# A change to a kernel

A Trainium2 kernel in raw Bass. Each change is traced through the code before it is run; then its result is given, and at the end why.

## The inputs

From the reference program:

~~~python
D_MODEL = 1024
BATCH = 1
SEQ = 512
DEPTH = 1
MEM_TOKENS = 256
D_FF = 2816
NORM_EPS = 1e-6
GDN_HEADS = 4
GDN_HEAD_DIM = 128
GDN_WIDTH = GDN_HEADS * GDN_HEAD_DIM
GDN_CONV = 4
GDN_CHUNK = 64
MOBA_HEADS = 4
MOBA_HEAD_DIM = 64
MOBA_WIDTH = MOBA_HEADS * MOBA_HEAD_DIM
MOBA_BLOCK = 256
MOBA_TOPK = 3
MOBA_Q_BLOCK = 128
MEM_HEADS = 4
MEM_HEAD_DIM = 64
MEM_WIDTH = MEM_HEADS * MEM_HEAD_DIM
D_MIX = GDN_WIDTH + MOBA_WIDTH + MEM_WIDTH
IN_SPLITS = (GDN_WIDTH, GDN_WIDTH, GDN_WIDTH, GDN_WIDTH, GDN_HEADS, GDN_HEADS,
             MOBA_WIDTH, MOBA_WIDTH, MOBA_WIDTH, MEM_WIDTH)
kernel_name = "hymba_gdn_moba_macaron_layer"
_drawn_inputs = setup_inputs
def setup_inputs(seed: int = 0) -> dict:
    key = jax.random.key(seed)
    ks = jax.random.split(key, 24)
    f32 = jnp.float32
    L = DEPTH
    d_in = sum(IN_SPLITS)
    def dense(k, fan_in, fan_out):
        return jax.random.normal(k, (L, fan_in, fan_out), f32) * fan_in ** -0.5
    def gain(k, n):
        return 1.0 + 0.02 * jax.random.normal(k, (L, n), f32)
    dt = jnp.exp(jax.random.uniform(ks[8], (L, GDN_HEADS), f32, math.log(1e-3), math.log(1e-1)))
    return {
        "x": jax.random.normal(ks[0], (BATCH, SEQ, D_MODEL), f32),
        "mem": jax.random.normal(ks[1], (BATCH, MEM_TOKENS, D_MODEL), f32),
        "ffn1_norm": gain(ks[2], D_MODEL),
        "ffn1_w_gate": dense(ks[3], D_MODEL, D_FF),
        "ffn1_w_up": dense(ks[4], D_MODEL, D_FF),
        "ffn1_w_down": dense(ks[5], D_FF, D_MODEL),
        "mix_norm": gain(ks[6], D_MODEL),
        "w_in": dense(ks[7], D_MODEL, d_in),
        "gdn_conv_w": jax.random.normal(ks[9], (L, GDN_CONV, 3 * GDN_WIDTH), f32) * GDN_CONV ** -0.5,
        "gdn_a_log": jnp.log(jax.random.uniform(ks[10], (L, GDN_HEADS), f32, 1.0, 16.0)),
        "gdn_dt_bias": dt + jnp.log(-jnp.expm1(-dt)),
        "gdn_out_norm": gain(ks[11], GDN_HEAD_DIM),
        "moba_q_norm": gain(ks[12], MOBA_HEAD_DIM),
        "moba_k_norm": gain(ks[13], MOBA_HEAD_DIM),
        "mem_norm": gain(ks[14], D_MODEL),
        "w_mem_kv": dense(ks[15], D_MODEL, 2 * MEM_WIDTH),
        "mem_q_norm": gain(ks[16], MEM_HEAD_DIM),
        "mem_k_norm": gain(ks[17], MEM_HEAD_DIM),
        "w_out": dense(ks[18], D_MIX, D_MODEL),
        "ffn2_norm": gain(ks[19], D_MODEL),
        "ffn2_w_gate": dense(ks[20], D_MODEL, D_FF),
        "ffn2_w_up": dense(ks[21], D_MODEL, D_FF),
        "ffn2_w_down": dense(ks[22], D_FF, D_MODEL),
    }
def setup_inputs(seed=0):
    import zlib
    import numpy as np
    out = dict(_drawn_inputs(seed))
    spreads = {}
    factors = {'ffn1_norm': 5.773,
     'mix_norm': 4.022,
     'gdn_out_norm': 20.352,
     'moba_q_norm': 196.241,
     'moba_k_norm': 144.86,
     'mem_norm': 32.981,
     'mem_q_norm': 27.458,
     'mem_k_norm': 33.616,
     'ffn2_norm': 34.517}
    for name, (base, spread) in spreads.items():
        noise = np.random.default_rng([zlib.crc32(name.encode()), seed]).standard_normal(out[name].shape)
        drawn = base * np.exp(spread * noise) if base else spread * noise
        out[name] = __import__('jax').numpy.asarray(drawn.astype(out[name].dtype))
    for name, factor in factors.items():
        out[name] = (out[name] * factor).astype(out[name].dtype)
    return out
~~~

## The kernel

This version passes the check below. Parts that the changes do not touch are left out, as marked.

~~~python
from contextlib import ExitStack
import concourse.bass as bass
from concourse import mybir
F32 = mybir.dt.float32
F32R = mybir.dt.float32r
ALU = mybir.AluOpType
ACT = mybir.ActivationFunctionType
AX = mybir.AxisListType
P = 128
T = 512
NC_ = T // P
D = 1024
KD = D // P
M = 256
MC = M // P
FG = 2816 // 256
H = 4
DH = 64
EPS = 1e-6
SCALE = DH ** -0.5
LEVELS = 7
SLOPES = [2.0 ** (-8.0 * (h + 1) / H) for h in range(H)]
# ... lines 23 to 48 left out
C_ID, C_UP, C_ONE, C_NEG, C_LEV = 0, P, 2 * P, 3 * P, 4 * P
# ... lines 50 to 62 left out
def build(nc, stream, fast_stream, x_in, mem_in, ab_in, small_in, const_in, out):
    with ExitStack() as ctx:
# ... lines 65 to 68 left out
        def place(name, shape, dt=F32, at=None):
# ... lines 70 to 99 left out
        ratt, _, _ = place("ratt", [P, 6, NC_, 2])
# ... lines 101 to 106 left out
        rowmax, _, _ = place("rowmax", [P, 4])
        negmax, _, _ = place("negmax", [P, 4])
# ... lines 109 to 117 left out
        mv, _, _ = place("mv", [P, NC_, M])
        ck, _, _ = place("ck", [P, 2, M])
        cv, _, _ = place("cv", [P, MC, M])
# ... lines 121 to 143 left out
        mem_prob = [place(f"mem_prob{i}", [P, M], at=(spare if i < 2 else xt_at + two + one) + i % 2 * M * 4)[0]
# ... lines 145 to 157 left out
        memx, _, nxt = place("memx", [P, KD, M], at=kt_at)
        memhi, _, nxt = place("memhi", [P, KD, M], F32R, at=nxt)
        memlo, _, nxt = place("memlo", [P, KD, M], F32R, at=nxt)
        memsq, _, _ = place("memsq", [P, KD, M], at=cq_at)
        warm, _, _ = place("warm", [P, T], F32R, at=mid)
        msum, _, _ = place("msum", [P, M], at=at_at + 3 * M * 4)
        p6_at = nxt2
        mksq, _, nxt2 = place("mksq", [P, 2, M], at=nxt2)
        ck_rows, _, _ = place("ck_rows", [P, MC, M], at=spare)
# ... lines 167 to 185 left out
        psum = [ctx.enter_context(nc.psum_tensor(f"bank{i}", [P, T], F32)) for i in range(8)]
        ident, upper = cst[:, C_ID:C_ID + P], cst[:, C_UP:C_UP + P]
        ones, negmask = cst[:, C_ONE:C_ONE + P], cst[:, C_NEG:C_NEG + P]
# ... lines 189 to 191 left out
        def over_heads(ap):
            return ap.unsqueeze(1).broadcast_to([P, H, DH])
# ... lines 194 to 200 left out
        def product(q, r):
            return slice(M + P * r + DH * q, M + P * r + DH * q + DH)
        def y_out(j, q):
            return slice(P * j + DH * q, P * j + DH * q + DH)
        def s_out(j, q):
            return slice(M + P * j + DH * q, M + P * j + DH * q + DH)
        def step(bank):
            return psum[bank][:, M:T].rearrange("p (j q t) -> p j q t", j=2, q=2)
# ... lines 209 to 264 left out
        dve_chain = sem("dve_chain")
# ... lines 266 to 285 left out
        gates_ready, rqk_ready, ratt_ready = sem("gates_ready"), sem("rqk_ready"), sem("ratt_ready")
# ... lines 287 to 295 left out
        s_ps, nm_ready, exp_done, pr_ready, pt_ps, pt_sb, pv_done, yb_hi, yb_lo = (
            sem(n) for n in ("s_ps", "nm_ready", "exp_done", "pr_ready", "pt_ps", "pt_sb", "pv_done",
# ... lines 298 to 321 left out
        SCORE_BANKS, TURN_BANKS = (2, 3), (7, 0)
# ... lines 323 to 401 left out
        def _(pool):
# ... lines 403 to 440 left out
            def masks(pair, l):
# ... lines 442 to 449 left out
                mask = level(l).unsqueeze(1).broadcast_to([P, 2 * H, DH])
# ... lines 451 to 477 left out
        def _(act):
# ... lines 479 to 504 left out
            def x_high(stage, gain, d):
                A.activation(x_hi[stage][:, d, :], x[:, d, :], ACT.Copy, scale=col(gain + d)).then_inc(a_hi, 1)
# ... lines 507 to 524 left out
            A.activation(gain_qk[:, 0:1], col(S_MQ), ACT.Copy, scale=col(S_MK)).then_inc(gain_ready, 1)
            A.activation(gain_qk[:, 1:2], col(S_CQ), ACT.Copy, scale=col(S_CK)).then_inc(gain_ready, 1)
            for i in range(2):
                act.wait_ge(mem_sems[i], 16)
                for k in range(4 * i, 4 * i + 4):
                    A.activation(memhi[:, k, :], memx[:, k, :], ACT.Copy, scale=col(S_GMEM + k)).then_inc(mem_hi, 1)
# ... lines 531 to 543 left out
            for c in range(MC):
                A.activation(ck_rows[:, c, :], psum[4 + c][:, 0:M], ACT.Copy).then_inc(ck_raw, 1)
                A.activation(mksq[:, c, :], psum[4 + c][:, 0:M], ACT.Square).then_inc(ck_sq, 1)
# ... lines 547 to 678 left out
                t_high(f, T_4)
                pieces_high(f, 0, 5, 3)
                hidden_high(f, 2)
            ffn_start(0)
            ffn_bodies(0)
            weight_hi(U_IN)
            def qk_square(q):
                act.wait_ge(qkv_ready, q + 1)
                if q == 4:
                    act.wait_ge(qk_turned, 1)
                A.activation(sqk[:, q % 4, :], qkv[:, q, :], ACT.Square).then_inc(sqk_ready, 1)
            def qk_row_copy(g):
                act.wait_ge(qk_rows, g + 1)
                A.activation(sqk[:, 0, :], psum[6][:], ACT.Copy).then_inc(qk_row_sb, 1)
            x_parts(1, S_GM, lambda d: act.wait_ge(x_added, KD * (FG - 1) + d + 1))
            weight_hi(U_IN + 1)
            for n in range(6):
                if n != 1:
                    weight_hi(U_IN + n + 2)
                if n == 0:
                    sqrt(1, NC_)
                    sqrt(2, MC)
                    sqrt(3, 4 * MC)
                for q in (2 * n, 2 * n + 1):
                    act.wait_ge(conv_done, q + 1)
                    A.activation(qkv[:, q, :], psum[CONV_BANKS[q % 2]][:], ACT.Silu).then_inc(qkv_ready, 1)
                    if q == 1:
                        weight_hi(U_IN + 3)
                    if q < 4:
                        qk_square(q)
                    elif q == 5:
                        qk_row_copy(0)
                    elif q == 7:
                        for t in (5, 6, 7, 4):
                            qk_square(t)
                    elif q == 9:
                        qk_row_copy(1)
            def square(i):
                src = (cq, mq, mk)[i // 2][:, i % 2, :]
                act.wait_ge(p_evac, 16 + i + 1)
                if i >= 4:
                    act.wait_ge(sqa_used, i - 3)
                A.activation(sqa[:, i % 4, :], src, ACT.Square).then_inc(sqa_ready, 1)
            def att_row_copy():
                act.wait_ge(att_summed, 1)
                A.activation(sqa[:, 2, :], psum[7][:], ACT.Copy).then_inc(att_row_sb, 1)
            def prep_decay(c):
                g = PREP_BANKS[c][0]
                act.wait_ge(dpre, c + 1)
                A.activation(decs[c][:], decs[c][:], ACT.Exp).then_inc(dexp, 1)
                A.activation(heads(g), heads(g), ACT.Exp).then_inc(eg_ready, 1)
            def prep_keys(c):
                act.wait_ge(prep_ps[3], c + 1)
                for h in range(H):
                    A.activation(kt[:, c, h, :], heads(PREP_BANKS[c][1])[:, h, :], ACT.Copy,
                                 scale=gcol(G_ET, h, c)).then_inc(kt_ready, 1)
            def prep_values(c):
                act.wait_ge(prep_ps[4], c + 1)
                for h in range(H):
                    A.activation(qkv[:, 8 + h, c * P:(c + 1) * P], heads(PREP_BANKS[c][2])[:, h, :],
                                 ACT.Copy, scale=gcol(G_IRK, h, c)).then_inc(bv_ready, 1)
            def level_copy(pair, l):
                act.wait_ge(y_ps, n_y(pair, l) + 1)
                if l < LAST:
                    for e in range(2):
                        A.activation(ty[pair][:, :, M + P * e:M + P * (e + 1)],
                                     psum[Y_BANKS[e]][:, 0:M].rearrange("p (j t) -> p j t", j=2),
                                     ACT.Copy).then_inc(y_sb, 1)
                    A.activation(ty[pair][:, :, 0:M], psum[T_BANK][:, :].rearrange("p (j t) -> p j t", j=2),
                                 ACT.Copy).then_inc(y_sb, 1)
                else:
                    y = ty[pair][half[1], :, :].rearrange("p j t -> p (j t)")[:, 0:T]
                    A.activation(y, psum[Y_BANKS[0]][half[1], :], ACT.Copy).then_inc(y_sb, 1)
                    for r in reversed(half):
                        A.activation(xt[r, 2 * pair:2 * pair + 2, :, r], pairs_of(T_BANK)[r, :, :, :],
                                     ACT.Copy).then_inc(y_sb, 1)
            def mem_weights(p, e):
                c, t = divmod(p, 2)
                a = 2 * p + e
                act.wait_ge(nm_ready, a + 1)
# ... lines 759 to 765 stand in the diff
                A.activation(mem_ptr[:], psum[TURN_BANKS[0]][:, :].rearrange("p (e b t) -> p e b t", e=2, b=MC),
                             ACT.Copy).then_inc(pt_sb, 1)
            def weights(p, e):
                c, t = divmod(p, 2)
                w = P * (c + 1)
                a = 2 * (NM + p) + e
                act.wait_ge(nm_ready, a + 1)
                act.wait_ge(pr_ready, a - 3)
                A.activation(prob[a % 4][:, 0:w], prob[a % 4][:, 0:w], ACT.Exp, bias=negmax[:, a % 4:a % 4 + 1],
                             scale=SLOPES[2 * t + e], accum_out=rowsum[:, a % 4:a % 4 + 1]).then_inc(exp_done, 1)
            def copy_both(p):
                n = p // 2 + 1
                act.wait_ge(pt_ps, n_turn(p) + 1)
                A.activation(ptr[p % 2][:, :, 0:n, :], psum[TURN_BANKS[0]][:, 0:2 * n * P].rearrange(
                    "p (e b t) -> p e b t", e=2, b=n), ACT.Copy).then_inc(pt_sb, 1)
            def copy(p, e):
                n = p // 2 + 1
                act.wait_ge(pt_ps, n_turn(p) + e + 1)
                A.activation(ptr[p % 2][:, e, 0:n, :], heads(TURN_BANKS[e])[:, 0:n, :], ACT.Copy).then_inc(pt_sb, 1)
            def result(p):
                c, t = divmod(p, 2)
                act.wait_ge(pv_done, NM + p + 1)
                A.activation(ahi[:, 4 + t, c * P:(c + 1) * P], psum[TURN_BANKS[0]][:, 0:P], ACT.Copy).then_inc(yb_hi, 1)
            def mem_result(t):
                act.wait_ge(ym_ready, NM)
                A.activation(ahi[:, 6 + t, :], cq[:, t, :], ACT.Copy).then_inc(ym_hi, 1)
            def scan_v(c):
                act.wait_ge(v_ps, c + 1)
                if c >= 1:
                    act.wait_ge(o_ps, c)
                A.activation(vsb[:], heads(SCAN_BANK), ACT.Copy).then_inc(v_sb, 1)
            def o_row_copy():
                act.wait_ge(o_rows, NC_ - 1)
                act.wait_ge(s_upd, 4 * (NC_ - 1))
                act.wait_ge(o_ps, NC_ - 1)
                A.activation(state[:, 0, 0:NC_ - 1, :], heads(STAT_BANK)[:, 0:NC_ - 1, :], ACT.Copy).then_inc(o_row_sb, 1)
            def silu_z(t):
                act.wait_ge(p_evac, 22 + t + 1)
                A.activation(z[:, t, :], z[:, t, :], ACT.Silu).then_inc(z_ready, 1)
            def scan_o(c):
                act.wait_ge(o_ps, c + 1)
                A.activation(qkv[:, 0:H, c * P:(c + 1) * P], heads(O_BANKS[c]), ACT.Copy).then_inc(o_sb, 1)
                A.activation(qkv[:, H:2 * H, c * P:(c + 1) * P], heads(O_BANKS[c]), ACT.Square).then_inc(o_sb, 1)
            sqrt(4, 32)
            weight_hi(U_IN + 8)
            act.wait_ge(g_dve, 1)
            A.activation(gate(G_EXP), gate(G_NEG), ACT.Exp).then_inc(g_act, 1)
            A.activation(gate(G_EB), gate(G_B), ACT.Exp, scale=-1.0).then_inc(g_act, 1)
            A.activation(rowmax[:], small[:, S_ALOG:S_ALOG + H], ACT.Exp).then_inc(g_act, 1)
            act.wait_ge(g_dve, 2)
            A.activation(gate(G_LN), gate(G_EXP), ACT.Ln).then_inc(g_act, 1)
            A.activation(gate(G_LB), gate(G_EB), ACT.Ln).then_inc(g_act, 1)
            act.wait_ge(rqk_ready, 1)
            act.wait_ge(g_act, 4)
            A.activation(gates[:, G_GK, :], rqk[:, H:2 * H, :].rearrange("p h c -> p (h c)"),
                         ACT.Ln).then_inc(g_act, 1)
            square(0)
            square(1)
            act.wait_ge(g_dve, 4)
            A.activation(gate(G_EG, 3), gate(G_GC, 3), ACT.Exp).then_inc(g_act, 1)
            weight_hi(U_IN + 9)
            weight_hi(U_IN + 10)
            sqrt(5, 16, 32)
            mem_weights(0, 0)
            act.wait_ge(gates_ready, 1)
            prep_decay(0)
            mem_weights(0, 1)
            prep_keys(0)
            square(2)
            square(3)
            prep_values(0)
            prep_decay(1)
            weight_hi(U_IN + 11)
            mem_weights(1, 0)
            mem_weights(1, 1)
            square(4)
            square(5)
            prep_keys(1)
            prep_values(1)
            att_row_copy()
            weight_hi(U_OUT)
            A.activation(pairs_pick[:], cst[:, C_PICK + 4:C_PICK + 8].unsqueeze(2).broadcast_to([P, 4, DH]),
# ... lines 848 to 952 left out
        def _(dve):
            V = nc.vector
            links = [0]
            def link(ins):
                links[0] += 1
                ins.then_inc(dve_chain, 1)
                dve.wait_ge(dve_chain, links[0])
            def mean(n, src, dst, scale):
                V.tensor_scalar(dst, src, scale, EPS, ALU.mult, ALU.add).then_inc(mean_ready, 1)
                dve.wait_ge(mean_ready, n + 1)
            def rsqrt(n, width, dst, done, c0=0):
# ... lines 964 to 969 left out
                V.scalar_tensor_tensor(out=dst, in0=t, scalar=1.5, in1=i0, op0=ALU.add,
# ... lines 971 to 976 left out
            def sum_tiles(sq, done):
                link(V.tensor_tensor(sq[:, 0:4, :], sq[:, 0:4, :], sq[:, 4:8, :], ALU.add))
                link(V.tensor_tensor(sq[:, 0:2, :], sq[:, 0:2, :], sq[:, 2:4, :], ALU.add))
                V.tensor_tensor(sq[:, 0, :], sq[:, 0, :], sq[:, 1, :], ALU.add).then_inc(done, 1)
# ... lines 981 to 991 left out
            def x_stat_wide(stage, n):
# ... lines 993 to 995 left out
                link(V.tensor_tensor(sq[:, 0:4, :], sq[:, 0:4, :], sq[:, 4:8, :], ALU.add))
# ... lines 997 to 999 left out
                link(V.tensor_tensor(sq[:, 0:2, :], sq[:, 0:2, :], sq[:, 2:4, :], ALU.add))
# ... lines 1001 to 1006 left out
                link(V.tensor_tensor(wide, sq[:, 0, :], sq[:, 1, :], ALU.add))
# ... lines 1008 to 1019 left out
                V.scalar_tensor_tensor(out=rbc[:], in0=total, scalar=1.5, in1=sq[:, 5, :], op0=ALU.add,
# ... lines 1021 to 1043 left out
            def mem_fold():
                dve.wait_ge(mem_sq, 1)
                link(V.tensor_tensor(memsq[:, 0:4, :], memsq[:, 0:4, :], memsq[:, 4:8, :], ALU.add))
            def mem_sums():
                link(V.tensor_tensor(memsq[:, 0:2, :], memsq[:, 0:2, :], memsq[:, 2:4, :], ALU.add))
                V.tensor_tensor(msum[:, :], memsq[:, 0, :], memsq[:, 1, :], ALU.add).then_inc(mem_sum, 1)
            def mem_norms():
# ... lines 1051 to 1057 left out
                by_head = rmem[:, 0:2, :].unsqueeze(3).broadcast_to([P, 2, MC, H])
# ... lines 1059 to 1065 left out
            def ck_scale():
                dve.wait_ge(ck_raw, MC)
                rows = ck_rows[:].rearrange("p c (h d) -> p (c h) d", h=H)
                V.tensor_tensor(rows, rows, rmk[:].rearrange("p c h -> p (c h)").unsqueeze(2).broadcast_to(
# ... lines 1070 to 1128 left out
            def first_sums(f, i, g):
# ... lines 1130 to 1136 left out
                link(V.tensor_tensor(s_[:, 0:2 * PIECE], r[:, PIECE:3 * PIECE], r[:, 2 * PIECE:4 * PIECE], ALU.add))
            def other_sums(f, i, g):
                r, s_ = raw_of(f, g), sums[f][g]
                V.tensor_tensor(s_[:, 2 * PIECE:3 * PIECE], s_[:, 0:PIECE], r[:, 3 * PIECE:4 * PIECE],
                                ALU.add).then_inc(s_ready, 1)
                dve.wait_ge(s_ready, 4 * (FAST * f + i) + 2 * g + 1)
                V.tensor_tensor(s_[:, 3 * PIECE:4 * PIECE], s_[:, 2 * PIECE:3 * PIECE], r[:, 0:PIECE],
                                ALU.add).then_inc(s_ready, 1)
# ... lines 1145 to 1155 left out
            def combine(f, i, g):
# ... lines 1157 to 1161 left out
                V.tensor_tensor(xb[:, HALF:T], yb[:, HALF:T], p6[:, g, :], ALU.add).then_inc(c22_done, 1)
            def fix(f, i, g):
# ... lines 1164 to 1167 left out
                V.tensor_tensor(yb[:, HALF:T], yb[:, HALF:T], u2[:, g, :], ALU.add).then_inc(y_fixed, 1)
# ... lines 1169 to 1182 left out
            def ffn_add(before, d):
                dve.wait_ge(down_done, before + (d + 1))
                V.scalar_tensor_tensor(out=x[:, d, :], in0=psum[4 + d % 4][:], scalar=0.5, in1=x[:, d, :],
                                       op0=ALU.mult, op1=ALU.add).then_inc(x_added, 1)
            def ffn(f):
# ... lines 1188 to 1196 left out
                if f == 0:
# ... lines 1198 to 1200 left out
                    for c in range(MC):
                        V.tensor_copy(cv[:, c, :], psum[4 + c][:, M:2 * M]).then_inc(cv_raw, 1)
                    link(V.tensor_reduce(rmk[:].rearrange("p c h -> p (c h)"),
                                         mksq[:].rearrange("p c (h d) -> p (c h) d", h=H), AX.X, ALU.add))
# ... lines 1205 to 1299 left out
            def conv(q):
# ... lines 1301 to 1306 left out
                for j in (1, 2):
                    link(V.scalar_tensor_tensor(out=o, in0=i[:, j:j + T], scalar=col(w + j), in1=o,
                                                op0=ALU.mult, op1=ALU.add))
                V.scalar_tensor_tensor(out=o, in0=i[:, 3:3 + T], scalar=col(w + 3), in1=o,
                                       op0=ALU.mult, op1=ALU.add).then_inc(conv_done, 1)
# ... lines 1312 to 1314 left out
            for q in range(12):
# ... lines 1316 to 1322 left out
                conv(q)
                if q == 9:
                    dve.wait_ge(qk_turned, 1)
                    V.tensor_scalar(token_sums(msq_[:, 0:16]), turned_sums, 1.0, EPS, ALU.mult,
                                    ALU.add).then_inc(qk_read, 1)
            def mv_evacuate(c):
                q = 12 + c
                tile = psum[in_bank(q)]
                dve.wait_ge(p_done, q + 1)
                V.tensor_scalar(mv[:, c, :], tile[:, 0:M], rtm[:, 1, c:c + 1], None, ALU.mult).then_inc(dve_chain, 1)
                V.scalar_tensor_tensor(out=gate_hc(G_A)[:, :, c], in0=tile[:, M:M + H], scalar=rtm[:, 1, c:c + 1],
                                       in1=small[:, S_DT:S_DT + H], op0=ALU.mult, op1=ALU.add).then_inc(dve_chain, 1)
                V.tensor_scalar(gate_hc(G_B)[:, :, c], tile[:, M + H:MV], rtm[:, 1, c:c + 1], None,
                                ALU.mult).then_inc(p_evac, 1)
                links[0] += 2
            dve.wait_ge(qk_turned, 2)
            dve.wait_ge(qk_read, 1)
            mean(4, turned_sums, token_sums(msq_[:, 16:32]), 1.0)
            def split_columns(src, values):
                link(V.tensor_copy(column_parts[:, 0, :], src))
                return V.tensor_tensor(column_parts[:, 1, :], values, column_parts[:, 0, :].bitcast(F32), ALU.subtract)
            def spread_blocks(turned_rows, c0):
                rows = turned_rows.rearrange("p (s t) -> p s t", s=2).unsqueeze(1).broadcast_to([P, H, 2, DH])
                own = cst[:, c0:c0 + 4].unsqueeze(2).unsqueeze(3).broadcast_to([P, H, 2, DH])
                return V.tensor_tensor(blocks.rearrange("p (h s) t -> p h s t", s=2), rows, own, ALU.mult)
            def decay_blocks():
                dve.wait_ge(g_pe, 2)
                spread_blocks(psum[6][:, P:2 * P], C_BLK).then_inc(g_dve, 1)
            def mk_blocks():
                dve.wait_ge(mkbc_ps, 1)
                spread_blocks(psum[0][:, 0:P], C_BLK + 4).then_inc(mk_ready, 1)
            V.memset(columns_[:], 0.0).then_inc(dve_chain, 1)
            links[0] += 1
            mv_evacuate(0)
            mv_evacuate(1)
            dve.wait_ge(dve_chain, links[0])
            dve.wait_ge(conv_done, 12)
            rsqrt(4, 32, rqk[:].rearrange("p t c -> p (t c)"), rqk_ready)
            mv_evacuate(2)
            mv_evacuate(3)
            dve.wait_ge(p_evac, 16)
            dve.wait_ge(dve_chain, links[0])
            V.scalar_tensor_tensor(out=gate(G_NEG), in0=gate(G_A), scalar=-1.0, in1=gate(G_A), op0=ALU.mult,
                                   op1=ALU.min).then_inc(g_dve, 1)
            dve.wait_ge(g_act, 1)
            V.tensor_scalar(gate(G_EXP), gate(G_EXP), 1.0, None, ALU.add).then_inc(dve_chain, 1)
            links[0] += 1
            dve.wait_ge(g_act, 2)
            link(V.tensor_scalar(gate(G_EB), gate(G_EB), 1.0, None, ALU.add))
            V.reciprocal(gate(G_BETA), gate(G_EB)).then_inc(g_dve, 1)
            evacuate(16, cq[:, 0, :])
            dve.wait_ge(g_act, 4)
            link(V.scalar_tensor_tensor(out=gate(G_LN), in0=gate(G_A), scalar=0.0, in1=gate(G_LN), op0=ALU.max,
                                        op1=ALU.add))
            V.scalar_tensor_tensor(out=gate_hc(G_G), in0=gate_hc(G_LN), scalar=-1.0,
                                   in1=rowmax[:].unsqueeze(2).broadcast_to([P, H, NC_]), op0=ALU.mult,
                                   op1=ALU.mult).then_inc(g_dve, 1)
            dve.wait_ge(g_pe, 1)
            link(V.tensor_copy(gates[:, G_GC:G_GC + 2, :], psum[6][:, 64:96].rearrange("p (n m) -> p n m", n=2)))
            V.tensor_copy(picks[:], cst[:, C_PICK:C_PICK + 4])
            split_columns(psum[6][:, 64:80], psum[6][:, 64:80])
            V.tensor_tensor(gate(G_GT), gate(G_GL), gate(G_GC), ALU.subtract).then_inc(g_dve, 1)
            evacuate(17, cq[:, 1, :])
            dve.wait_ge(g_act, 7)
            link(V.scalar_tensor_tensor(out=gate(G_GK), in0=gate(G_GK), scalar=-2.0, in1=gate(G_GC), op0=ALU.mult,
                                        op1=ALU.add))
            link(V.tensor_tensor(gate(G_GK), gate(G_GK), gate(G_LB), ALU.add))
            rq = rqk[:, 0:H, :].rearrange("p h c -> p (h c)")
            rk = rqk[:, H:2 * H, :].rearrange("p h c -> p (h c)")
            link(V.tensor_tensor(gates[:, G_RKB, :], rk, gates[:, G_BETA, :], ALU.mult))
            link(V.tensor_scalar(gate(G_SR), gate(G_EG), -1.0, None, ALU.mult))
            link(V.tensor_tensor(gates[:, G_IRK, :], rk, msq_[:, 16:32], ALU.mult))
            link(V.tensor_tensor(gates[:, G_ET, :], rk, gates[:, G_ET, :], ALU.mult))
            link(V.tensor_tensor(gates[:, G_ET, :], gates[:, G_RKB, :], gates[:, G_ET, :], ALU.mult))
            V.tensor_scalar(rq, rq, float(P) ** -0.5, None, ALU.mult).then_inc(gates_ready, 1)
            def mem_norm():
                dve.wait_ge(sqa_used, 2)
                mean(5, psum[7][:, 32:48], msq_[:, 32:48], 1.0 / DH)
                decay_blocks()
                rsqrt(5, 16, ratt[:, 4:6, :, :].rearrange("p t c e -> p (t c e)"), dve_chain, 32)
# ... lines 1403 to 1409 stand in the diff
                     msq_[:, 0:32].rearrange("p (j c e) -> p j c e", j=4, c=NC_), 1.0 / DH)
            def qk_norm_end():
                rsqrt(6, 32, ratt[:, 0:4, :, :].rearrange("p t c e -> p (t c e)"), dve_chain)
                links[0] += 1
                dve.wait_ge(dve_chain, links[0])
                keys = ratt[:, 2:4, :, :].rearrange("p t c e -> p (t c e)")
                split_columns(keys, keys)
                for h in range(H):
                    r = ratt[:, h // 2, :, h % 2]
                    V.tensor_scalar(r, r, SCALE / SLOPES[h], None, ALU.mult).then_inc(ratt_ready, 1)
            def mk_scale(t):
                dve.wait_ge(mkbc_ps, t + 2)
                V.scalar_tensor_tensor(out=mk[:, t, :], in0=psum[0][:], scalar=gain_qk[:, 0:1],
                                       in1=mk[:, t, :], op0=ALU.mult, op1=ALU.mult).then_inc(mk_ready, 1)
            def prep_decay(c):
                dve.wait_ge(prep_ps[0], c + 1)
                if 1 <= c <= 2:
                    dve.wait_ge(at_ready, 2 * c)
                    dve.wait_ge(pt_ready, c)
                for h in range(H):
                    i = V.scalar_tensor_tensor(out=decs[c][:, h, :], in0=heads(PREP_BANKS[c][0])[:, h, :],
                                               scalar=gcol(G_GK, h, c), in1=negmask, op0=ALU.subtract, op1=ALU.add)
                i.then_inc(dpre, 1)
            def prep(c):
                kb = PREP_BANKS[c][1]
                dve.wait_ge(dexp, c + 1)
                if c >= 2:
                    dve.wait_ge(b_ready, n_b(1, 0))
                    dve.wait_ge(y_ps, n_y(0, LAST) + 1)
                dve.wait_ge(prep_ps[1], c + 1)
                V.tensor_tensor(at_[half[0], c % 2, :, :], heads(kb)[half[0], :, :], decs[c][half[0], :, :],
                                ALU.mult).then_inc(at_ready, 1)
                V.tensor_tensor(at_[half[1], c % 2, :, 0:DH], heads(kb)[half[1], :, half[1]],
                                decs[c][half[1], :, half[1]], ALU.mult).then_inc(at_ready, 1)
            def prep_scores(c):
                qb = PREP_BANKS[c][2]
                dve.wait_ge(dexp, c + 1)
                dve.wait_ge(prep_ps[2], c + 1)
                if c >= 2:
                    dve.wait_ge(xyx_ps, n_y(0, LAST) + 1)
                V.tensor_tensor(pt[:, c, :, :], heads(qb), decs[c][:], ALU.mult).then_inc(pt_ready, 1)
            def prep_query(c):
                gb = PREP_BANKS[c][0]
                dve.wait_ge(prep_ps[2], c + 1)
                dve.wait_ge(eg_ready, c + 1)
                V.tensor_tensor(qkv[:, 0:H, c * P:(c + 1) * P], qkv[:, 0:H, c * P:(c + 1) * P], heads(gb),
                                ALU.mult).then_inc(qe_ready, 1)
            def level_zero(pair):
                dve.wait_ge(bt_ps, pair + 1)
                V.tensor_tensor(xn[pair][:].rearrange("p j h t -> p (j h) t"),
                                cst[:, C_IDC:C_IDC + DH].unsqueeze(1).broadcast_to([P, 2 * H, DH]),
                                psum[Y_BANKS[0]][:, :].rearrange("p (m t) -> p m t", m=2 * H),
                                ALU.subtract).then_inc(x_upd, 2)
            def level_update(pair, l):
                dve.wait_ge(xyx_ps, n_y(pair, l) + 1)
                if l < LAST:
                    dve.wait_ge(x_upd, n_x(pair, l))
                    for e in range(2):
                        x_e = xn[pair][:, :, e::2, :]
                        V.tensor_tensor(x_e, x_e, step(Y_BANKS[e]), ALU.subtract).then_inc(x_upd, 1)
                else:
                    V.tensor_scalar(xt[half[0], 2 * pair:2 * pair + 2, :, half[1]],
                                    pairs_of(Y_BANKS[0])[half[0], :, :, :], -1.0, None, ALU.mult).then_inc(x_upd, 2)
            def mem_max(p, e):
# ... lines 1474 to 1483 stand in the diff
                rel = cst[:, C_REL + T - w:C_REL + T]
                a = 2 * (NM + p) + e
                m4 = slice(a % 4, a % 4 + 1)
                dve.wait_ge(s_ps, a + 1)
                if p >= 2:
                    dve.wait_ge(pt_ps, n_turn(p - 2) + (e + 1 if p >= 6 else 1))
                link(V.scalar_tensor_tensor(out=prob[a % 4][:, 0:w], in0=psum[SCORE_BANKS[e]][:, 0:w],
                                            scalar=ratt[:, t, c, e:e + 1], in1=rel, op0=ALU.mult, op1=ALU.add))
                link(V.tensor_reduce(rowmax[:, m4], prob[a % 4][:, 0:w], AX.X, ALU.max))
                V.tensor_scalar(negmax[:, m4], rowmax[:, m4], -SLOPES[2 * t + e], None, ALU.mult).then_inc(nm_ready, 1)
            def scaled(a, tile):
                m4 = slice(a % 4, a % 4 + 1)
                dve.wait_ge(exp_done, a + 1)
                link(V.reciprocal(rowinv[:, m4], rowsum[:, m4]))
                V.tensor_scalar(tile, tile, rowinv[:, m4], None, ALU.mult).then_inc(pr_ready, 1)
            def mem_scale(p, e):
                a = 2 * p + e
                scaled(a, mem_prob[a % 4][:, :])
            def scale(p, e):
                a = 2 * (NM + p) + e
                scaled(a, prob[a % 4][:, 0:P * (p // 2 + 1)])
            def mem_out(p):
                c, t = divmod(p, 2)
                dve.wait_ge(pv_done, p + 1)
                V.tensor_copy(cq[:, t, c * P:(c + 1) * P], psum[TURN_BANKS[0]][:, 0:P]).then_inc(ym_ready, 1)
            def result_low(p):
                c, t = divmod(p, 2)
                dve.wait_ge(yb_hi, p + 1)
                V.tensor_tensor(alo[:, 4 + t, c * P:(c + 1) * P], psum[TURN_BANKS[0]][:, 0:P],
                                ahi[:, 4 + t, c * P:(c + 1) * P].bitcast(F32), ALU.subtract).then_inc(yb_lo, 1)
            def mem_low_part(t):
                dve.wait_ge(ym_hi, t + 1)
                V.tensor_tensor(alo[:, 6 + t, :], cq[:, t, :], ahi[:, 6 + t, :].bitcast(F32),
                                ALU.subtract).then_inc(ym_lo, 1)
            def scan_r(c):
                dve.wait_ge(ks_ps, c)
                if c >= 2:
                    dve.wait_ge(v_ps, c)
                for h in range(H):
                    V.scalar_tensor_tensor(out=rsb[:, h, :], in0=heads(SCAN_BANK)[:, h, :], scalar=gcol(G_SR, h, c),
                                           in1=qkv[:, 8 + h, c * P:(c + 1) * P], op0=ALU.mult,
                                           op1=ALU.add).then_inc(r_sb, 1)
            def scan_s(c):
                dve.wait_ge(kv_ps, c + 1)
                if c == 0:
                    V.tensor_copy(state[:, 1, :, :], heads(SCAN_BANK)).then_inc(s_upd, 4)
                else:
                    dve.wait_ge(s_upd, 4 * c)
                    for h in range(H):
                        V.scalar_tensor_tensor(out=state[:, (c + 1) % 2, h, :], in0=state[:, c % 2, h, :],
                                               scalar=gcol(G_EGL, h, c), in1=heads(SCAN_BANK)[:, h, :],
                                               op0=ALU.mult, op1=ALU.add).then_inc(s_upd, 1)
            evacuate(18, mq[:, 0, :])
            mem_norm()
            prep_decay(0)
            evacuate(19, mq[:, 1, :])
            mem_max(0, 0)
            prep(0)
            prep_scores(0)
            prep_query(0)
            mem_max(0, 1)
            evacuate(20, mk[:, 0, :])
            prep_decay(1)
            prep(1)
            mem_max(1, 0)
            mem_max(1, 1)
            prep_scores(1)
            evacuate(21, mk[:, 1, :])
            prep_query(1)
            mem_scale(0, 0)
            mem_scale(0, 1)
            mem_scale(1, 0)
            mem_scale(1, 1)
            mem_max(2, 0)
            qk_norm()
            level_zero(0)
            mem_max(2, 1)
            evacuate(22, z[:, 0, :])
            evacuate(23, z[:, 1, :])
            level_update(0, 1)
# ... lines 1564 to 1615 left out
            scale(0, 0)
            mem_out(7)
            scale(0, 1)
# ... lines 1619 to 1621 left out
            scale(1, 0)
            scale(1, 1)
# ... lines 1624 to 1628 left out
            scale(2, 0)
# ... lines 1630 to 1632 left out
            scale(2, 1)
            level_update(1, 2)
            scan_r(1)
            scale(3, 0)
            row_max(4, 0)
            level_update(1, 3)
            scale(3, 1)
# ... lines 1640 to 1647 left out
            scale(4, 0)
            scale(4, 1)
            scale(5, 0)
# ... lines 1651 to 1654 left out
            scale(5, 1)
            scale(6, 0)
# ... lines 1657 to 1659 left out
            scale(6, 1)
# ... lines 1661 to 1665 left out
            scale(7, 0)
            scan_r(3)
            scale(7, 1)
# ... lines 1669 to 1679 left out
            V.tensor_tensor(gates[:, 0:8, :], gates[:, G_GC:G_GC + 1, :].broadcast_to([P, 8, 16]),
                            rq.unsqueeze(1).broadcast_to([P, 8, 16]), ALU.mult).then_inc(ro_ready, 1)
# ... lines 1682 to 1697 left out
            for d in range(KD):
                dve.wait_ge(wo_ps, d + 1)
                V.tensor_tensor(x[:, d, :], x[:, d, :], psum[4 + d % 4][:], ALU.add).then_inc(xo_added, 1)
# ... lines 1701 to 1708 left out
        def _(pe):
# ... lines 1710 to 1740 left out
            def x_spread(stage):
                pe.wait_ge(rtm_ready, 1)
                for c in range(NC_):
                    i = spread(STAT_BANKS[stage][1], c * P, rtm[:, stage, c:c + 1].broadcast_to([P, P]))
                i.then_inc(rbc_ps, 1)
            def mem_keys_values():
                for k in range(KD):
# ... lines 1748 to 1755 left out
                    for c in range(MC):
                        i = split_product(psum[4 + c][:], wparts(U_MEM + k // 4, k % 4, 0, 2 * M, 2 * M),
# ... lines 1758 to 1766 left out
            def ck_turn():
                pe.wait_ge(rmk_ready, 2)
                pe.wait_ge(r_ready, 2)
                for j in range(2):
                    for c in range(MC):
                        i = E.transpose(psum[CK_BANK][:, j * M + c * P:j * M + (c + 1) * P],
# ... lines 1773 to 2002 left out
            def mk_turn():
                pe.wait_ge(ratt_ready, 2)
                pe.wait_ge(p_evac, 23)
                E.transpose(psum[0][:, 0:P], columns_[:], ident).then_inc(mkbc_ps, 1)
            def block_decay(c):
# ... lines 2008 to 2012 left out
                E.matmul(psum[PREP_BANKS[c][0]][:], picks[:, c:c + 1].broadcast_to([P, P]), blocks,
                         start=True, stop=True).then_inc(prep_ps[0], 1)
            def prep_decay(c):
# ... lines 2016 to 2019 left out
                for h in range(H):
                    i = E.matmul(heads(PREP_BANKS[c][0])[:, h, :], gcol(G_G, h, c).broadcast_to([P, P]), upper,
# ... lines 2022 to 2068 left out
            def level_first(pair, l):
# ... lines 2070 to 2075 left out
                if l < LAST:
# ... lines 2077 to 2083 left out
                    for j in range(2):
                        for q in range(2):
                            i = E.transpose(psum[T_BANK][:, M * j + P * q:M * j + P * q + P],
# ... lines 2087 to 2115 left out
            def mem_scores(p):
# ... lines 2117 to 2124 left out
                for e in range(2):
                    E.matmul(psum[SCORE_BANKS[e]][:, 0:M], cq[half[e], t, cs], ck[half[e], t, :], start=True,
# ... lines 2127 to 2148 left out
            def scores(p):
# ... lines 2150 to 2154 left out
                for e in range(2):
                    if p == 0:
                        pe.wait_ge(exp_done, 2 * NM - 1 + e)
                    else:
                        pe.wait_ge(nm_ready, 2 * (NM + p) - 1 + e)
                    E.matmul(psum[SCORE_BANKS[e]][:, 0:w], mq[half[e], t, cs], mk[half[e], t, 0:w], start=True,
# ... lines 2161 to 2432 left out
            for c in range(NC_):
                for h in range(H):
                    rows = slice(32 * h, 32 * h + 32)
                    pick = 32 * h + h * NC_ + c
                    i = E.matmul(psum[h][:, c * P:(c + 1) * P], ident[rows, pick:pick + 1].broadcast_to([32, P]),
# ... lines 2438 to 2463 left out
    row = i % DH
# ... lines 2465 to 2482 left out
def kernel(**inputs):
# ... lines 2484 to 2512 left out
    units = [both[:, 0], both[:, 1]] + [w_kv[DH * 8 * i:DH * 8 * (i + 1)].reshape(4, P, 2 * M).transpose(1, 0, 2).reshape(P, 8 * M)
# ... lines 2514 to 2520 left out
    small = np.concatenate(
# ... lines 2522 to 2524 left out
        + [np.broadcast_to(a[n], (P, H)) for n in ("gdn_a_log", "gdn_dt_bias")], axis=1)
    fast = [x for n in ("ffn1", "ffn2") for x in fast_units(*(a[f"{n}_w_{k}"][0] for k in ("gate", "up", "down")))]
    arrays = {
# ... lines 2528 to 2530 left out
        "mem_in": a["mem"][0].T.reshape(KD, P, M).transpose(1, 0, 2),
# ... lines 2532 to 2542 left out
~~~

## The check

Each version is built for the chip and then run in the instruction-level simulator with its race detector on. The run must end, and the outputs must be finite and agree with the reference within bounds. A version can fail by a data race, a semaphore race, a deadlock, NaN or inf, wrong values, a read of memory that it has not written, or a refusal by the build. The simulator fills memory that was never written with NaN and refuses most reads of bytes that still belong to an earlier tile.

## Change 1, to the kernel above

~~~diff
--- before.py
+++ after.py
@@ -759,7 +759,7 @@
                 if p >= 2:
                     act.wait_ge(pt_ps, p - 1)
                 A.activation(mem_prob[a % 4][:, :], psum[SCORE_BANKS[e]][:, 0:M], ACT.Exp,
-                             bias=negmax[:, a % 4:a % 4 + 1], scale=ratt[:, 4 + t, c, e:e + 1],
+                             bias=negmax[:, a % 4:a % 4 + 1], scale=-1.0,
                              accum_out=rowsum[:, a % 4:a % 4 + 1]).then_inc(exp_done, 1)
             def mem_copy(p):
                 act.wait_ge(pt_ps, p + 1)
@@ -1403,7 +1403,7 @@
                 links[0] += 1
                 dve.wait_ge(dve_chain, links[0])
                 r = ratt[:, 4:6, :, :].rearrange("p t c e -> p (t c e)")
-                V.tensor_scalar(r, r, SCALE, None, ALU.mult).then_inc(ratt_ready, 1)
+                V.tensor_scalar(r, r, -SCALE, None, ALU.mult).then_inc(ratt_ready, 1)
             def qk_norm():
                 dve.wait_ge(sqa_used, 3)
                 mean(6, psum[7][:].rearrange("p (c j t) -> p j c t", c=NC_, j=4)[:, :, :, 0:2],
@@ -1474,10 +1474,11 @@
                 c, t = divmod(p, 2)
                 a = 2 * p + e
                 m4 = slice(a % 4, a % 4 + 1)
+                scores_ = psum[SCORE_BANKS[e]][:, 0:M]
                 dve.wait_ge(s_ps, a + 1)
-                link(V.tensor_reduce(rowmax[:, m4], psum[SCORE_BANKS[e]][:, 0:M], AX.X, ALU.max))
-                V.tensor_scalar(negmax[:, m4], rowmax[:, m4], ratt[:, 4 + t, c, e:e + 1], -1.0, ALU.mult,
-                                ALU.mult).then_inc(nm_ready, 1)
+                V.tensor_tensor_reduce(out=scores_, in0=scores_, in1=negmask[:, P - 1:P].broadcast_to([P, M]),
+                                       scale=ratt[:, 4 + t, c, e:e + 1], scalar=3e38, op0=ALU.add, op1=ALU.min,
+                                       accum_out=negmax[:, m4]).then_inc(nm_ready, 1)
             def row_max(p, e):
                 c, t = divmod(p, 2)
                 w = P * (c + 1)
~~~

### Trace

1. The hunks, in order.
   - `mem_weights`: the Exp scale goes from `ratt[:, 4 + t, c, e:e + 1]` to `-1.0`. It reads bank 2 or 3 and `negmax`.
   - `mem_norm`: `ratt[:, 4:6]` is multiplied by `-SCALE` instead of `SCALE`, and `ratt_ready` still rises by 1.
   - `mem_max`: a linked reduce into `rowmax` and a multiply into `negmax` become one `tensor_tensor_reduce`. It writes `psum[SCORE_BANKS[e]][:, 0:M]` in place and `negmax[:, m4]`, with one `nm_ready` increment.

2. Algebra. Let k = r*SCALE > 0. `ratt` now holds -k, the stored tile is -k*s, and the min seeded with 3e38 gives -k*max(s). The Exp forms exp(-1.0*(-k*s) - k*max(s)) = exp(k*(s-max)), the old value. The maximum element is rounded the same way in tile and accumulator, so its exponent is 0. `rowsum` therefore stays at least 1.

3. Is the added column zero? `prep_decay` adds `negmask` to a cumulative gate whose matmul uses `upper`: partition = key, free = token, and keys up to the token are kept. `prep_scores` needs the diagonal too. Column P-1 = 127 keeps all keys 0 to 127, so it adds 0. The lines that fill `cst` are left out, but this use fixes the column.

4. Operand rules. `in0` is [128,256] fp32 in PSUM. `in1` is an SBUF [128,1] column broadcast to [128,256], so there is only one PSUM tensor input. The output is 4-byte fp32 at bank offset 0, 1024 of 2048 bytes. In-place use keeps element order, since a PSUM operand excludes the 2-port modes. The Trainium skill does not say whether `scale` takes a pointer in this instruction. An immediate Exp scale beside a pointer bias is ordinary.

5. New PSUM write against its neighbours. For a=0 the PE writes bank 2 and raises `s_ps`; `dve.wait_ge(s_ps, 1)` precedes the DVE read and write. ACT waits `nm_ready` 1 on that instruction, so its read follows the write. For a=1 the same holds on bank 3, and for a=4 on bank 2. At the handover `scores(0)` waits `exp_done` 2*NM-1 for e=0, which covers the last memory head on bank 2, and 2*NM for bank 3. Each exp follows its DVE write. The waits in `mem_scores` are left out, but they already had to protect the exp's read, which now comes after the write.

6. `negmax[:, a % 4]` is reused at a+4. Bank e returns every two heads, so `s_ps` for a=4 already follows the exp of a=2, and in-order ACT has finished a=0. `nm_ready` counts are unchanged: one per head.

7. `rowmax` no longer gets memory maxima. Its remaining readers are the `G_G` product, earlier, and `row_max`, which writes its slot before reading it. Nothing printed reads a memory maximum.

8. The removed `link` took a `dve_chain` increment and a wait. `links[0]` is counted as the code is built, so later DVE targets shrink together. Does any read lose its order? `mem_max(0, 0)` now reads `ratt[:, 4:6]` in its first instruction. The writer is the `-SCALE` multiply, and formerly the reduce's completion wait stood between.

9. Between writer and reader the DVE runs four `scalar_tensor_tensor` of `prep_decay(0)` and `evacuate(19)`, with waits on `prep_ps[0]`, `p_done` and `s_ps`. The skill's VectorE page reports that an adjacent same-engine scalar read comes back stale and that one intervening DVE op removes it; five lie here. It also says AWS's compiler still wants a semaphore. Whether `s_ps` 1 implies the write depends on `mem_scores`' left-out waits and on `evacuate`'s body. No printed line shows the edge, and none excludes it.

10. Heads of p=1 and a=1: `prep(0)` waits `dexp` 1, ACT raised it after `dpre` 1, and `dpre` is behind the `ratt` write. That closes them. The other DVE successors carry their own waits: `dexp` in `prep`, `exp_done` in `scaled`, `x_upd` in `level_update`.

11. Other readers of the sign: printed uses of `ratt[:, 4 + t]` were exactly the two changed ones. `row_max` and `qk_norm_end` use indices 0 to 3. `mk_turn` only counts `ratt_ready`, unchanged.

12. Weighing: values, counts and PSUM ordering hold. The riskiest new access is the first head's `ratt` read, separated by five DVE instructions but by no printed semaphore edge. Second is the pointer `scale`. The in-place PSUM write is closed by `act.wait_ge(nm_ready, a + 1)`. The forecast is a pass, with a data race as the main alternative.

Verdict before the run: it passes the check (chance of passing: 60 in 100).

### Result

The version failed with a data race.

~~~text
RaceCondition: Single-core race (core 0)
READ(ratt_65) without proper synchronization with prior op WRITE(ratt_65) which is DVE instruction #485, but this READ is only synchronized with DVE instructions through #484.
Prior Instruction I-3312 : DVE TensorScalarPtr wait:S[dve_chain]>=140 out=[dt.float32@ratt_65_set+32:[[48, 128], [1, 16]]] in=[dt.float32@ratt_65_set+32:[[48, 128], [1, 16]], -0.125] op0=AluOpType.mult reverse0=False op1=AluOpType.bypass reverse1=False apply_transpose=False is_tensor_scalar_addr=False is_scalar_tensor_tensor=False is_tensor_tensor_scan=False negate_second_output=False  update:S[ratt_ready]++1
Current Instruction I-3321 : DVE TENSOR_TENSOR_REDUCE_ADD_MIN wait:S[s_ps]>=1 out=[dt.float32@bank2_set:[[512, 128], [1, 256]], dt.float32@negmax_73_set:[[4, 128], [1, 1]]] in=[dt.float32@bank2_set:[[512, 128], [1, 256]], dt.float32@cst_56_set+511:[[1490, 128], [0, 256]], 300000000000000000000000000000000000000, dt.float32@ratt_65_set+32:[[48, 128], [1, 1]]] isa_opcode=174 verify=True op_name=TENSOR_TENSOR_REDUCE_ADD_MIN rd1_en=True subdim=0 shape=CustomDveShape.TTSS imm2=0.0 row=1 perf_max=0 stateful=False 
~~~

## Trying a fix

Step 9 found it: the first `mem_max` reads `ratt_65` at +32 as `scale`, synchronized only through DVE #484, while the `-0.125` multiply is #485. Steps 8 and 9 name the lost link. A wait on `ratt_ready` 1 after that multiply restores the edge for every head.

~~~diff
--- before.py
+++ after.py
@@ -1405,4 +1405,5 @@
                 r = ratt[:, 4:6, :, :].rearrange("p t c e -> p (t c e)")
                 V.tensor_scalar(r, r, -SCALE, None, ALU.mult).then_inc(ratt_ready, 1)
+                dve.wait_ge(ratt_ready, 1)
             def qk_norm():
                 dve.wait_ge(sqa_used, 3)
~~~

The multiply raises `ratt_ready` to 1, and the wait precedes every `mem_max`, so the read follows the write. The increments in `qk_norm_end` come later on the DVE, after the wait, so no count changes and no cycle forms. What remains is a fault that the race hid: the in-place write to bank 2 or 3, whose guards in `mem_scores` are left out, or the operand order of the new reduce. A pass is more likely than not. Chance of passing: 80 in 100.

The patched version passed the check.

The run confirms that the missing edge was the fault and that no second one lay behind it; the patched version was not run on a chip. The patch cures it. "Steps 8 and 9 name the lost link" is off: only step 8 names it. The wait also holds back `prep_decay(0)` and `evacuate(19, mq[:, 1, :])`, an overlap that a wait in `mem_max`, before the reduce, would keep.

## Why change 1 failed

The rule comes from the message: a DVE read must be synchronized with an earlier DVE write of the same bytes, and queue order does not count. Before the change, the linked reduce touched no `ratt`, but the `dve_chain` wait on that later DVE instruction covered the write too.

On a chip the stale read is unlikely. The VectorE page measured that one intervening DVE op removes it, and four operations of `prep_decay(0)` alone lie between. The same page says AWS's compiler still requires a semaphore. The chip case was not run.

The trace in hindsight. Steps 8 and 9 reached the exact pair and the lost protection, but step 9 ended with "No printed line shows the edge, and none excludes it", and step 12 turned that into a forecast of a pass. It was assumed that an unseen wait might supply the edge, and the chip measurement about an intervening operation was given weight in a question that the race detector decides.

The printed code leaned the other way. The write's only increment is on `ratt_ready`. In the failing version the only printed wait on it is `pe.wait_ge(ratt_ready, 2)` in `mk_turn`. The printed operands of the memory score matmul, `cq` and `ck`, need no `ratt`.

Step 9's "five" counts one operation for `evacuate(19)`, whose body is not printed; four are certain. Step 6 claims more than it shows, since it rests on waits of `mem_scores` that are not printed.

Step 4's doubt about a pointer `scale` was no fault: the patched version keeps that operand.

To carry over. When a change fuses away a linked instruction on the DVE, list every earlier DVE write that its completion wait covered and find, for each, a semaphore edge that the DVE waits on, or an explicit drain, at or before its first later DVE reader. For the race detector, intervening operations on the same queue are not such an edge.
